# A change to a kernel

A Trainium2 kernel in raw Bass. Each change is traced through the code before it is run; then its result is given, and at the end why.

## The inputs

From the reference program:

~~~python
D_MODEL = 1024
BATCH = 1
SEQ = 1024
DEPTH = 2
DEC_BATCH = 8
DEC_SEQ = 4
PAST_LEN = 256
PAGE_SIZE = 128
N_MIXERS = 2
N_CONV_LAYERS = (DEPTH + 1) // 2
N_ATTN_LAYERS = DEPTH // 2
N_HEADS = 16
HEAD_DIM = D_MODEL // N_HEADS
CONV_WIDTH = 3
D_FF = 2816
Q_BLOCK = 128
NORM_EPS = 1e-6
SB_BIAS_MEAN = -6.0
kernel_name = "hybrid_shortconv_stickbreaking_convffn_step"
_drawn_inputs = setup_inputs
def setup_inputs(seed: int = 0) -> dict:
    key = jax.random.key(seed)
    ks = jax.random.split(key, 24)
    n_pages = PAST_LEN // PAGE_SIZE
    n_used = DEC_BATCH * n_pages
    n_pool = (5 * n_used + 3) // 4
    nrm = jax.random.normal
    f32 = jnp.float32
    d, w = D_MODEL, CONV_WIDTH
    perm = jax.random.permutation(ks[0], n_pool)[:n_used]
    page_table = perm.reshape(DEC_BATCH, n_pages).astype(jnp.int32)
    return {
        "x_prompt": nrm(ks[1], (BATCH, SEQ, d), f32),
        "x_sample": nrm(ks[2], (DEC_BATCH, DEC_SEQ, d), f32),
        "cache_k": nrm(ks[3], (N_ATTN_LAYERS, n_pool, PAGE_SIZE, N_HEADS, HEAD_DIM), f32),
        "cache_v": nrm(ks[4], (N_ATTN_LAYERS, n_pool, PAGE_SIZE, N_HEADS, HEAD_DIM), f32),
        "state_conv": nrm(ks[5], (N_CONV_LAYERS, DEC_BATCH, w - 1, d), f32),
        "state_ffn": nrm(ks[6], (DEPTH, DEC_BATCH, w - 1, D_FF), f32),
        "page_table": page_table,
        "norm_mix": 1.0 + 0.02 * nrm(ks[7], (DEPTH, d), f32),
        "norm_ffn": 1.0 + 0.02 * nrm(ks[8], (DEPTH, d), f32),
        "norm_final": 1.0 + 0.02 * nrm(ks[9], (d,), f32),
        "w_sc_in": nrm(ks[10], (N_CONV_LAYERS, d, 3 * d), f32) * d ** -0.5,
        "w_sc_dw": nrm(ks[11], (N_CONV_LAYERS, w, d), f32) * w ** -0.5,
        "w_sc_out": nrm(ks[12], (N_CONV_LAYERS, d, d), f32) * d ** -0.5,
        "w_qkv": nrm(ks[13], (N_ATTN_LAYERS, d, 3 * d), f32) * d ** -0.5,
        "w_o": nrm(ks[14], (N_ATTN_LAYERS, d, d), f32) * d ** -0.5,
        "sb_bias": SB_BIAS_MEAN + 0.5 * nrm(ks[19], (N_ATTN_LAYERS, N_HEADS), f32),
        "w_ffn_up": nrm(ks[15], (DEPTH, d, 2 * D_FF), f32) * d ** -0.5,
        "w_ffn_dw": nrm(ks[16], (DEPTH, w, D_FF), f32) * w ** -0.5,
        "b_ffn_dw": 0.01 * nrm(ks[17], (DEPTH, D_FF), f32),
        "w_ffn_down": nrm(ks[18], (DEPTH, D_FF, d), f32) * D_FF ** -0.5,
    }
def setup_inputs(seed=0):
    import zlib
    import numpy as np
    out = dict(_drawn_inputs(seed))
    spreads = {}
    factors = {'norm_final': 8.123,
     'sb_bias': 29.728,
     'b_ffn_dw': 8.0,
     'cache_k': 8.0,
     'cache_v': 8.0,
     'w_o': 8.0}
    for name, (base, spread) in spreads.items():
        noise = np.random.default_rng([zlib.crc32(name.encode()), seed]).standard_normal(out[name].shape)
        drawn = base * np.exp(spread * noise) if base else spread * noise
        out[name] = __import__('jax').numpy.asarray(drawn.astype(out[name].dtype))
    for name, factor in factors.items():
        out[name] = (out[name] * factor).astype(out[name].dtype)
    return out
~~~

## The kernel

This version passes the check below. Parts that the changes do not touch are left out, as marked.

~~~python
import concourse.bass as bass
from concourse import mybir
from contextlib import ExitStack
P = 128
D = 1024
KC = D // P
SEQ = 1024
NB, NT = 8, 4
NS = NB * NT
T = SEQ + NS
TJ = 3
TW = T // TJ
# ... lines 13 to 16 left out
PAGES, PG = 2, 128
PAST = PAGES * PG
EPS = 1e-6
MASKED = -1e30
N_SC_IN, N_SC_OUT, N_FFN, N_QKV, N_WO = 3 * KC, KC, 3 * FC, 3 * KC, KC
# ... lines 22 to 24 left out
T_QKV = T_FFN0 + N_FFN
T_WO = T_QKV + N_QKV
T_FFN1 = T_WO + N_WO
N_TILES = T_FFN1 + N_FFN
RAW, SPLIT = 2, 3
# ... lines 30 to 63 left out
RING, QUAD_BANK, MEAN_BANK = 6, 6, 7
WARM = 9
RING_BANK = [3, 4, 5, 0, 1, 2]
FIRST_BANK = RING_BANK + [0, 1, 2]
# ... lines 68 to 74 left out
STEPS = QT
# ... lines 76 to 79 left out
CHUNKS = 3 * TJ
PER_HEAD = 2 * STEPS
# ... lines 82 to 104 left out
def build(nc, x_in, weights, taps_sc, taps_ffn, state_sc, state_ffn, gains, bias_heads, bias_rows,
          cache_k, cache_v, pages, mask_new, ident_in, ident_b_in,
# ... lines 107 to 109 left out
    ds = bass.ds
    ctx = ExitStack()
    with ctx:
# ... lines 113 to 116 left out
        top = [base]
        def at(offset, name, shape, dt):
            return nc.alloc_sbuf_tensor_at(name, shape, dt, offset=offset)
        def size(shape, dt):
            n = 1
            for d in shape[1:]:
                n *= d
            return -(-n * (2 if dt == bf16 else 4) // 32) * 32
        def sb(name, shape, dt=f32):
            t = at(top[0], name, shape, dt)
            top[0] += size(shape, dt)
            assert top[0] <= base + arena, name
            return t
        x = sb("x", [P, KC, T])
        h_at = top[0]
# ... lines 132 to 137 stand in the diff
        mean = sb("mean", [P, P])
        ident = sb("ident", [P, P])
        ident_b = sb("ident_b", [P, P], bf16)
        new_b = sb("new_b", [P, NB // 2, NS], bf16)
        gain = sb("gain", [P, 5, KC])
        tap_sc = sb("tap_sc", [P, KC, CW + 1])
        tap_ffn = sb("tap_ffn", [P, 2 * FC, CW + 1])
        st_sc = sb("st_sc", [P, KC, NB, CW - 1])
        st_ffn = sb("st_ffn", [P, 2 * FC, NB, CW - 1])
        new_sc = sb("new_sc", [P, KC, (1 + NB) * (CW - 1)])
# ... lines 148 to 153 left out
        page_row = sb("page_row", [1, NB * PAGES], i32)
        rstd = sb("rstd", [P, T])
        overlay = top[0]
        mixed = sb("mixed", [P, KC, T])
        after_mixed = top[0]
        ext = [sb(f"ext{n}", [P, T + CW - 1]) for n in range(2)]
        smp = [sb(f"smp{n}", [P, NB, CW - 1 + NT]) for n in range(2)]
        y = [sb(f"y{n}", [P, T]) for n in range(2)]
        square = [sb(f"square{n}", [P, T]) for n in range(2)]
        total = sb("total", [P, T])
        c_gate = [sb(f"c_gate{n}", [P, T]) for n in range(2)]
        new_ffn = sb("new_ffn", [P, FC, (1 + NB) * (CW - 1)])
        rstd2 = total
        quad = sb("quad", [P, TW])
        after_ffn = top[0]
        top[0] = overlay
        a_hi = sb("a_hi", [P, 2, 2, T], f32r)
        a_lo = sb("a_lo", [P, 2, 2, T], f32r)
        assert top[0] == after_mixed
        q_s = sb("q_s", [P, KC, NS])
# ... lines 174 to 179 stand in the diff
        v_t = sb("v_t", [P, T])
        v_rows = sb("v_rows", [P, QT, P])
        w_second = [sb(f"w_second{h}", [P, 4, P]) for h in range(2)]
        sample_at = top[0]
        top[0] = base
        beta = [[sb(f"beta{n}{h}", [P, SEQ]) for h in range(2)] for n in range(2)]
        keep = [sb(f"keep{h}", [P, SEQ]) for h in range(2)]
        prod = sb("prod", [P, SEQ + 1])
        w_first = [sb(f"w_first{h}", [P, 4, P]) for h in range(2)]
        assert top[0] <= h_at
# ... lines 190 to 203 stand in the diff
        out = [bank[0], bank[1]]
        spare = bank[2]
        def result(s):
            return out[s][:, :, 0:TW]
        score = [out[1][:, 0:2, :].rearrange("p a b -> p (a b)"), spare[:, :, :].rearrange("p a b -> p (a b)")]
        def wide(t):
            return t.rearrange("p (a b) -> p a b", a=TJ)
# ... lines 211 to 215 left out
        attended = out[0][:, 1, :]
# ... lines 217 to 221 left out
        sample_bank = out[0][:, 0, :]
        def page_k(n):
            return pages_at[n // 2][:, :, 2 * PG * (n % 2):2 * PG * (n % 2) + 2 * PG]
# ... lines 225 to 230 left out
        def sem(name):
            return ctx.enter_context(nc.semaphore(name))
        raw_loaded = [sem(f"raw_loaded{n}") for n in range(RAW)]
        w_high = sem("w_high")
        w_split = sem("w_split")
# ... lines 236 to 266 left out
        lin_taken = sem("lin_taken")
# ... lines 268 to 270 left out
        k_stored = sem("k_stored")
# ... lines 272 to 291 left out
        v_ready = sem("v_ready")
        scored = sem("scored")
        beta_done = sem("beta_done")
        keep_done = sem("keep_done")
        scanned = sem("scanned")
        weighed = sem("weighed")
        turn_done = sem("turn_done")
# ... lines 299 to 304 stand in the diff
        s_set = sem("s_set")
        s_scored = sem("s_scored")
        s_beta = sem("s_beta")
        s_keep = sem("s_keep")
        s_scan = sem("s_scan")
        s_weighed = sem("s_weighed")
        s_turned = sem("s_turned")
        s_wt = sem("s_wt")
        s_full = sem("s_full")
        s_vturned = sem("s_vturned")
        s_vnew = sem("s_vnew")
# ... lines 316 to 319 left out
        def store_y(engine, half):
            for j in range(TJ):
                for q in (half, half + 2):
# ... lines 323 to 330 left out
        def _(sp):
            def load_tile(n, slot):
                sp.wait_ge(w_split, n + 1)
                sp.dma_start(raw[slot][:, :], weights[ds(n, 1), :, :].rearrange("o p n -> p (o n)")).then_inc(raw_loaded[slot], 16)
            sp.sem_inc(w_split, RAW)
            load_tile(0, 0)
            for f in range(1, KC, 2):
                sp.dma_start(x[:, f, tokens(0)], x_in[f, :, tokens(0)]).then_inc(x_loaded[f], 16)
            for j in range(1, TJ):
                for g in range(2):
                    rows = slice(g * KC // 2, (g + 1) * KC // 2)
                    sp.dma_start(x[:, rows, tokens(j)],
                                 x_in[rows, :, tokens(j)].rearrange("f p t -> p f t")).then_inc(x_rest[j - 1][g], 16)
                if j == 1:
                    load_tile(1, 1)
            sp.dma_start(tap_sc[:, :, :], taps_sc).then_inc(consts, 16)
            sp.dma_start(st_sc[:, :, :, :], state_sc).then_inc(state_loaded, 16)
            sp.dma_start(page_row[:, :], pages).then_inc(page_ids, 16)
            sp.dma_start(tap_ffn[:, :, :], taps_ffn).then_inc(consts, 16)
            sp.dma_start(ident[:, :], ident_in).then_inc(consts, 16)
            sp.dma_start(ident_b[:, :], ident_b_in).then_inc(consts, 16)
            for n in range(2, UNROLL):
                load_tile(n, n % RAW)
            sp.dma_start(new_b[:, :, :], mask_new).then_inc(consts, 16)
            sp.dma_start(bias_h[:, 0, :], bias_heads).then_inc(consts, 16)
            sp.dma_start(bias_r[:, 0:1], bias_rows).then_inc(consts, 16)
            sp.dma_start(st_ffn[:, :, :, :], state_ffn).then_inc(state_loaded, 16)
            early = T_WO - 2
            assert early % UNROLL == 0
            with sp.Fori(1, early // UNROLL) as i:
                for u in range(UNROLL):
                    load_tile(i * UNROLL + u, u % RAW)
            sp.wait_ge(page_ids, 16)
            def page(n, g):
                return sp.value_load(page_row[0:1, n * PAGES + g:n * PAGES + g + 1],
                                     min_val=0, max_val=cache_k.shape[0] - 1)
# ... lines 367 to 394 stand in the diff
                sp.dma_start(x[:, f, :], x_spill[f, :, :]).then_inc(x_back, 16)
            load_tile(T_WO + 3, (T_WO + 3) % RAW)
            early = T_WO + 4
            rest = N_TILES - early
            with sp.Fori(0, rest // UNROLL) as i:
                for u in range(UNROLL):
                    load_tile(i * UNROLL + (early + u), u % RAW)
            for n in range(rest - rest % UNROLL, rest):
                load_tile(early + n, n % RAW)
            store_y(sp, 0)
        @block.gpsimd
        def _(pool):
            def split_tile(n, slot, ring, nth):
# ... lines 408 to 412 left out
                nc.gpsimd.tensor_tensor(w_lo[ring][:, :], raw[slot][:, :], w_hi[ring][:, :].bitcast(f32),
                                        ALU.subtract).then_inc(w_split, 1)
            pool.sem_inc(w_used, SPLIT - 1)
            pool.wait_ge(raw_loaded[0], 16)
            for half in range(2):
                cols = slice(half * D // 2, (half + 1) * D // 2)
                nc.gpsimd.tensor_copy(w_hi[0][:, cols], raw[0][:, cols]).then_inc(first_high, 1)
                pool.wait_ge(first_high, half + 1)
                nc.gpsimd.tensor_tensor(w_lo[0][:, cols], raw[0][:, cols], w_hi[0][:, cols].bitcast(f32),
                                        ALU.subtract).then_inc(w_split if half else first_half, 1)
            pool.wait_ge(w_split, RAW + 1)
            pool.wait_ge(second_low, 1)
            pool.sem_inc(w_split, 1)
            pool.sem_inc(w_high, 2)
            for n in range(2, UNROLL):
                split_tile(n, n % RAW, n % SPLIT, n // RAW + 1)
            with pool.Fori(1, N_TILES // UNROLL) as i:
                for u in range(UNROLL):
                    split_tile(i * UNROLL + u, u % RAW, u % SPLIT, i * (UNROLL // RAW) + (u // RAW + 1))
            for n in range(N_TILES - N_TILES % UNROLL, N_TILES):
                split_tile(n, n % RAW, n % SPLIT, n // RAW + 1)
# ... lines 434 to 440 left out
        def _(pe):
            def three(o, w, c0, hi, lo, first, last, counts=False):
                mm = nc.tensor.matmul(o, w_hi[w][:, c0:c0 + P], hi, start=first, stop=False)
                if counts:
                    mm.then_inc(w_used, 1)
# ... lines 446 to 456 left out
            def linear(tile, ring, s, fill, midway=None):
                pe.wait_ge(w_split, tile + (RAW + 1))
                pe.wait_ge(taken[s], fill + 1)
                for k in range(KC):
                    for j in range(TJ):
                        mm = three(out[s][:, j, 0:TW], ring, k * P, h_hi[:, k, tokens(j)],
# ... lines 463 to 465 left out
                mm.then_inc(full[s], 1)
            def first_linear(tile, s, fill, h_base):
                pe.wait_ge(w_split, tile + (RAW + 1))
                pe.wait_ge(taken[s], fill + 1)
                for j in range(TJ):
                    for k in range(KC):
                        pe.wait_ge(h_ready, h_base + j * KC + k + 1)
                        mm = three(out[s][:, j, 0:TW], tile % SPLIT, k * P, h_hi[:, k, tokens(j)],
                                   h_lo[:, k, tokens(j)], k == 0, k == KC - 1, k == j == 0)
                mm.then_inc(full[s], 1)
            def opening_tile():
                pe.wait_ge(taken[1], FREE["sc_in"][1] + 1)
                for j in range(TJ):
                    for k in range(KC + 1):
                        o = out[1][:, j, 0:TW]
                        if k < KC:
# ... lines 482 to 484 left out
                            mm = nc.tensor.matmul(o, w_hi[0][:, k * P:k * P + P], h_hi[:, k, tokens(j)], start=k == 0, stop=False)
                            if j == k == 0:
                                mm.then_inc(w_used, 1)
                        if k:
# ... lines 489 to 493 left out
                            if j == 0 and k == KC // 2 + 1:
                                pe.wait_ge(w_split, RAW + 1)
                            mm = nc.tensor.matmul(o, w_lo[0][:, c0:c0 + P], h_hi[:, k - 1, tokens(j)], start=False, stop=k == KC)
                mm.then_inc(full[1], 1)
            def second_tile():
                pe.wait_ge(second_high, 1)
                pe.wait_ge(taken[0], FREE["sc_in"][0] + 1)
                for j in range(TJ):
                    mm = nc.tensor.matmul(out[0][:, j, 0:TW], w_hi[1][:, 0:P], h_hi[:, 0, tokens(j)], start=True, stop=False)
                    if j == 0:
                        mm.then_inc(w_used, 1)
# ... lines 505 to 508 left out
                for k in range(1, KC):
                    for j in range(TJ):
                        mm = three(out[0][:, j, 0:TW], 1, k * P, h_hi[:, k, tokens(j)],
# ... lines 512 to 516 left out
                mm.then_inc(full[0], 1)
            def last_linear(tile, s, fill):
                pe.wait_ge(w_split, tile + (RAW + 1))
                pe.wait_ge(taken[s], fill + 1)
                for j in range(TJ):
                    for k in range(KC):
                        mm = three(out[s][:, j, 0:TW], tile % SPLIT, k * P, h_hi[:, k, tokens(j)],
                                   h_lo[:, k, tokens(j)], k == 0, k == KC - 1, k == j == 0)
                    mm.then_inc(block_full, 1)
# ... lines 526 to 545 left out
            def down(tile, ring0, k0, name, trip, slot, group, early_release):
# ... lines 547 to 550 left out
                for f, kk in order:
                    s = (k0 + f + 1) % 2
                    if f == 0:
                        pe.wait_ge(w_split, tile + (RAW + 1 + kk))
# ... lines 555 to 557 left out
                    for j in range(TJ):
                        mm = three(out[s][:, j, 0:TW], (ring0 + kk) % SPLIT, f * P,
# ... lines 560 to 562 left out
                    if kk == 1:
                        mm.then_inc(full[s], 1)
            def last_down(tile, name_after, group, base, nth, mean_after):
                def half(c, kk):
# ... lines 567 to 569 left out
                pe.wait_ge(w_split, tile + (RAW + 1))
# ... lines 571 to 575 left out
                pe.wait_ge(w_split, tile + (RAW + 2))
                pe.wait_ge(a_ready, group * 2 + 4)
                for c in range(BLOCKS):
# ... lines 579 to 585 left out
                    half(c, 1).then_inc(block_full, 1)
# ... lines 587 to 591 left out
            def sum_four(nth, n):
# ... lines 593 to 595 left out
                for g in range(4):
                    mm = nc.tensor.matmul(projected(QUAD_BANK)[32 * g:32 * g + 32, :], mean[:, 0:32], square_of(nth, 4 * n + g),
                                          start=n % 2 == 0, stop=n % 2 == 1, skip_group_check=True)
                mm.then_inc(quads, 1)
# ... lines 600 to 640 left out
            def scores(count, s, par):
                i, width = TILE[s], WIDTH[s]
                pe.wait_ge(keep_done, count(PER_HEAD, 2 * s + 2))
                for n0 in range(0, width, 512):
                    n1 = min(n0 + 512, width)
                    for h in range(2):
                        rows = slice(DH * h, DH * h + DH)
                        mm = nc.tensor.matmul(score[h][:, n0:n1], q_t[par][rows, i * P:(i + 1) * P],
                                         k_t[par][rows, n0:n1], start=True, stop=True)
                        if n1 == width:
                            mm.then_inc(scored, 1)
            def project(count, n, bank_n, chunks=range(KC), h_base=None):
                w, j = n // TJ, n % TJ
                ring = (T_QKV + w) % SPLIT
                for k in chunks:
                    if k == 0 and j == 0:
                        pe.wait_ge(w_split, count(3, T_QKV + w + (RAW + 1)))
                    if h_base is not None:
                        pe.wait_ge(h_ready, h_base + j * KC + k + 1)
                    o = late if bank_n is None else projected(bank_n)
                    mm = three(o, ring, k * P, h_hi[:, k, j * TW:(j + 1) * TW],
                               h_lo[:, k, j * TW:(j + 1) * TW], k == 0, k == KC - 1, (j, k) == USED_AT[w])
                    if k == KC - 1:
                        mm.then_inc(lin_full, 1)
            def turn(count, s, u):
                for h in range(2):
                    if u == 0:
                        pe.wait_ge(weighed, count(PER_HEAD, 2 * s + h + 2))
                    if u == 1:
                        pe.wait_ge(first_copied, count(PER_HEAD, 2 * s + h + 1 + FIRST_0))
                    elif s == 0:
                        pe.wait_ge(v_ready, count(2, 2))
                    elif WIDE[s - 1]:
                        pe.wait_ge(second_copied, count(PER_SECOND, second_done(s - 1) - 1 + h))
                    else:
                        pe.wait_ge(first_copied, count(PER_HEAD, 2 * (s - 1) + h + 1 + FIRST_0))
                    for b in blocks(s, u):
                        mm = nc.tensor.transpose(turned_to(s, h, 4 * P)[:, (b - 4 * u) * P:(b - 4 * u + 1) * P],
                                                 beta[s % 2][h][:, b * P:(b + 1) * P], ident[:, :])
                    mm.then_inc(turn_done, 1)
            def turn_v(count):
                pe.wait_ge(lin_taken, count(CHUNKS, CHUNKS))
                pe.wait_ge(first_copied, count(PER_HEAD, FIRST_0))
                for b in range(QT):
                    mm = nc.tensor.transpose(turned[b // 4][:, b % 4 * P:(b % 4 + 1) * P],
                                             v_t[:, b * P:(b + 1) * P], ident[:, :])
                mm.then_inc(v_turned, 1)
            def values(count, s, u, new_values=False):
                i = TILE[s]
                if u == 0:
                    pe.wait_ge(first_copied, count(PER_HEAD, 2 * s + 2 + FIRST_0))
                    if new_values and s == 0:
                        pe.wait_ge(s_vnew, 2)
                    if s == 0:
                        pe.wait_ge(att_out, count(2, OUT_0))
                    elif s == 4:
# ... lines 697 to 700 left out
                for b in blocks(s, u):
                    for h in range(2):
                        cols = slice(DH * h, DH * h + DH)
                        mm = nc.tensor.matmul(attended[cols, i % 4 * P:(i % 4 + 1) * P], v_rows[:, b, cols],
                                              w[h][:, b - 4 * u, :], start=b == 0, stop=b == i)
                mm.then_inc(pv_done, 1)
            def attend(count, after, par):
                for s in range(STEPS):
                    if s + 1 < STEPS:
                        scores(count, s + 1, par)
                    else:
                        pe.wait_ge(lin_taken, after(CHUNKS, 2 * TJ))
# ... lines 713 to 717 left out
                    if ahead:
                        pe.wait_ge(lin_taken, after(CHUNKS, s))
# ... lines 720 to 723 left out
                    elif WIDE[s]:
                        if not ahead:
                            pe.wait_ge(lin_taken, after(CHUNKS, s))
# ... lines 727 to 729 left out
                    else:
                        pe.wait_ge(lin_taken, after(CHUNKS, s))
# ... lines 732 to 736 left out
            for n in range(CHUNKS):
                if n < RING:
                    pe.wait_ge(block_taken, TAKEN_FFN0 + BLOCKS - RING + n + 1)
                else:
                    pe.wait_ge(lin_taken, n - TJ + 1)
                project(first, n, FIRST_BANK[n], h_base=H_QKV if n < TJ else None)
                if n == 0:
                    fold_mean(2, 1)
                    pair_of_sums(2, 2)
                if n == 1:
                    fold_mean(2, 2)
                if n == 2 * TJ:
                    pe.wait_ge(lin_taken, 2 * TJ)
# ... lines 750 to 776 stand in the diff
                        for g in range(2):
                            c, r = cc + g * KC // 2, 64 * b + 32 * g
                            nc.tensor.matmul(sample_bank[r:r + 32, PAST:PAST + NS], q_rows[:, c * P + r:c * P + r + 32],
                                             k_s[:, c, :], start=cc == 0, stop=False, skip_group_check=True)
                nc.tensor.matmul(sample_bank[:, PAST:PAST + NS], ident_b[:, :], new_b[:, bp, :], start=False,
                                 stop=True, skip_group_check=True).then_inc(s_scored, 1)
            def sample_turn(bp):
                pe.wait_ge(s_weighed, bp + 1)
                for g in range(PAGES):
                    nc.tensor.transpose(sample_bank[:, g * P:(g + 1) * P], beta_s[:, g * P:(g + 1) * P], ident[:, :])
                nc.tensor.transpose(sample_bank[0:NS, PAST:PAST + P], beta_s[:, PAST:PAST + NS],
                                    ident[:, :]).then_inc(s_turned, 1)
            def sample_values(bp):
                pe.wait_ge(s_wt, bp + 1)
                for r in range(0, P, 32):
                    g = r // 32 % 2
                    nc.tensor.matmul(sample_bank[r:r + 32, :], w_ts[0:NS, PAGES, r:r + 32],
                                     v_new[:, 512 * g:512 * g + 512], start=True, stop=False, skip_group_check=True)
                for b in range(2):
                    pe.wait_ge(page_v_in[2 * (bp % 2) + b], (bp // 2 + 1) * 32)
                for page in range(PAGES):
                    for r in range(0, P, 32):
                        b, g = r // 64, r // 32 % 2
                        mm = nc.tensor.matmul(sample_bank[r:r + 32, :], w_ts[:, page, r:r + 32],
                                              page_v(2 * (bp % 2) + b, page)[:, g, :], start=False,
                                              stop=page == PAGES - 1, skip_group_check=True)
                mm.then_inc(s_full, 1)
            def sample_out(bp):
                pe.wait_ge(s_o_rows, bp + 1)
                for cc in range(KC // 2):
                    mm = nc.tensor.transpose(sample_bank[:, cc * P:(cc + 1) * P], o_rows[:, cc * P:(cc + 1) * P], ident[:, :])
                mm.then_inc(s_o_turned, 1)
            def attend_last(count):
                for s in range(STEPS):
                    bp = s // 2
# ... lines 812 to 819 stand in the diff
                        sample_turn(bp)
                    elif s:
                        sample_out(bp - 1)
# ... lines 823 to 830 stand in the diff
                sample_out(NB // 2 - 1)
            attend_last(pair_count(KC - 1))
            tiles_of("wo", T_WO, H_WO)
            ffn(1)
            sum_four(4, QUADS - 1)
            fold_mean(4, 2)
        @block.scalar
        def _(act):
            def act_op(o, i, func=ACT.Copy, **kw):
                return nc.scalar.activation(o, i, func, **kw)
# ... lines 841 to 844 left out
            def high(nth, f, j):
                act_op(h_hi[:, f, tokens(j)], x[:, f, tokens(j)], scale=gain[:, nth, f:f + 1]).then_inc(h_high, 1)
            def square_block(nth, f, j, nth_square):
                if nth_square >= 2:
                    act.wait_ge(summed, SUM_BASE[nth] + nth_square - 1)
                act_op(square[f % 2][:, tokens(j)], x[:, f, tokens(j)], ACT.Square).then_inc(squared, 1)
            def square_in_ring(nth, c):
                if c >= SQUARE_RING:
                    act.wait_ge(quads, QUADS * (nth // 2) + (c - SQUARE_RING) // 4 + 1)
                act_op(square_of(nth, c), x[:, c % KC, tokens(c // KC)], ACT.Square).then_inc(squared, 1)
            def copy_sums(nth, j):
# ... lines 856 to 858 left out
                act_op(quad[:, :], projected(QUAD_BANK)).then_inc(quad_copied, 1)
            def root(nth, j, n):
                act.wait_ge(mean_full, TJ * nth + j + 1)
                act_op(total[:, tokens(j)], projected(n), ACT.Sqrt, bias=eps[:, 0:1]).then_inc(root_made, 1)
# ... lines 863 to 865 left out
            def copy_gate(m):
# ... lines 867 to 870 left out
                act_op(wide(c_gate[n][:, :]), result(s)).then_inc(taken[s], 1)
            def first_norm():
                act.preload_act_table(ACT.Sqrt)
                for j in range(TJ):
# ... lines 875 to 877 left out
                    if j == 1:
                        act.wait_ge(raw_loaded[1], 16)
                        act_op(w_hi[1][:, :], raw[1][:, :]).then_inc(second_high, 1)
# ... lines 881 to 890 left out
            def norm_of_projection(nth, name, base):
                act.preload_act_table(ACT.Sqrt)
                for f in range(KC - 1):
# ... lines 894 to 897 left out
                    act_op(square[f % 2][:, :], x[:, f, :], ACT.Square).then_inc(squared, 1)
# ... lines 899 to 919 left out
            def final_norm():
                act.preload_act_table(ACT.Sqrt)
                for c in range(BLOCKS):
# ... lines 923 to 925 left out
                    if f >= Y_BY_DVE[j]:
                        act_op(y_rows[:, f, tokens(j)], x[:, f, tokens(j)], scale=gain[:, 4, f:f + 1]).then_inc(y_gained, 1)
# ... lines 928 to 933 left out
            def split_mixed(ready, begun=0):
                for j in range(TJ):
                    for f in range(begun if j == 0 else 0, KC):
                        ready(f, j)
                        act_op(h_hi[:, f, tokens(j)], mixed[:, f, tokens(j)]).then_inc(h_high, 1)
            def split_early(chunks):
                act.wait_ge(s_scored, NB // 2)
                for f in chunks:
                    act_op(h_hi[:, f, tokens(0)], mixed[:, f, tokens(0)]).then_inc(h_high, 1)
            def samples(m, par, states, kept):
                tokens = ext[par][:, CW - 1 + SEQ:CW - 1 + T].rearrange("p (b t) -> p b t", t=NT)
                act_op(smp[par][:, :, CW - 1:], tokens).then_inc(smp_full, 1)
                act_op(smp[par][:, :, 0:CW - 1], states).then_inc(smp_full, 1)
                act_op(kept[:, 0:CW - 1], ext[par][:, SEQ:SEQ + CW - 1]).then_inc(smp_full, 1)
                act_op(kept[:, CW - 1:].rearrange("p (b t) -> p b t", t=CW - 1),
                       tokens[:, :, NT - CW + 1:]).then_inc(smp_full, 1)
            def ffn_chunk(m, par, chunk, layer, k, trip, slot, group):
# ... lines 951 to 959 left out
                act_op(y[par][:, :], y[par][:, :], ACT.Silu, bias=bias_now[par][:, :]).then_inc(silued, 1)
# ... lines 961 to 964 left out
                act_op(a_hi[:, slot, par, :], y[par][:, :]).then_inc(a_high, 1)
# ... lines 966 to 983 left out
            act_op(bias_h[:, 1, :], bias_h[:, 0, :], scale=-1.0).then_inc(negated, 1)
            act_op(bias_r[:, 1:2], bias_r[:, 0:1], scale=-1.0).then_inc(negated, 1)
# ... lines 986 to 994 left out
            def mixed_ready(f, j):
                if f == 0:
                    act.wait_ge(block_full, B_SC_IN + j + 1)
                elif f == KC - 1:
# ... lines 999 to 1009 left out
            def new_tokens(count, dst, src, copied):
                act_op(dst[:, ds(count(1, 0), 1), :].rearrange("p o t -> p (o t)"), src[:, SEQ:T]).then_inc(copied, 1)
            def bias_of(count, par):
                act_op(bias_pair[par][:, :, :], bias_h[:, :, ds(count(2, 0), 2)]).then_inc(pair_bias_set, 1)
                act.wait_ge(pair_bias_set, count(1, 1))
            def store_k(count, par):
                act.wait_ge(lin_taken, count(CHUNKS, TJ))
                act.dma_start(k_out[ds(count(1, 0), 1), :, :].rearrange("o p t -> p (o t)"),
                              k_t[par][:, :]).then_inc(k_stored, 16)
                new_tokens(count, k_s, k_t[par], k_copied)
            def keep_q(count, par):
                act.wait_ge(lin_taken, count(CHUNKS, 2 * TJ))
                new_tokens(count, q_s, q_t[par], q_copied)
            def store_v(count):
                act.wait_ge(lin_taken, count(CHUNKS, CHUNKS))
                act.dma_start(v_out[ds(count(1, 0), 1), :, :].rearrange("o p t -> p (o t)"),
                              v_t[:, :]).then_inc(v_stored, 16)
                new_tokens(count, v_s, v_t, v_copied)
            def sigmoids(count, s, par, heads=range(2)):
                for h in heads:
                    width = WIDTH[s]
                    act.wait_ge(scored, count(PER_HEAD, 2 * s + h + 1))
                    before = s - 2
                    act.wait_ge(turn_done, count(PER_TURN, turns(before, int(WIDE[before]), h) + TURN_0))
                    act_op(beta[s % 2][h][:, 0:width], score[h][:, 0:width], ACT.Sigmoid,
                           bias=bias_pair[par][:, 0, h:h + 1]).then_inc(beta_done, 1)
                    act.wait_ge(scanned, count(PER_HEAD, 2 * s + h + 1))
                    act_op(keep[h][:, 0:width], score[h][:, 0:width], ACT.Sigmoid, scale=-1.0,
                           bias=bias_pair[par][:, 1, h:h + 1]).then_inc(keep_done, 1)
            def copy_first(count, s):
                n = len(blocks(s, 0))
                act.wait_ge(pv_done, count(PER_VALUES, values_done(s - 1, 0) + VALUES_0))
                for h in range(2):
                    act.wait_ge(turn_done, count(PER_TURN, turns(s, 0, 1 if s == STEPS - 1 else h) + TURN_0))
                    act_op(w_first[h][:, 0:n, :].rearrange("p a b -> p (a b)"),
                           turned_to(s, h, n * P)).then_inc(first_copied, 1)
            def copy_second(count, s):
                n = len(blocks(s, 1))
                act.wait_ge(pv_done, count(PER_VALUES, values_done(s - 1 if s else 3 - STEPS, 1) + VALUES_0))
                for h in range(2):
                    act.wait_ge(turn_done, count(PER_TURN, turns(s, 1, h) + TURN_0))
                    act_op(w_second[h][:, 0:n, :].rearrange("p a b -> p (a b)"),
                           turned[h][:, 0:n * P]).then_inc(second_copied, 1)
            def take_attended(count, s, u, half):
                act.wait_ge(pv_done, count(PER_VALUES, values_done(s, u) + VALUES_0))
                act_op(mixed[:, ds(count(1, 0), 1), 512 * half:512 * half + 512].rearrange("p o t -> p (o t)"),
                       attended).then_inc(att_out, 1)
            def attend(count, after, par):
                for s in range(STEPS):
# ... lines 1059 to 1064 left out
                    else:
                        if s + 1 < STEPS:
                            sigmoids(count, s + 1, par)
                        elif after is not None:
# ... lines 1069 to 1083 left out
            first = pair_count(0)
            store_k(first, 0)
            keep_q(first, 0)
            bias_of(first, 0)
            act.wait_ge(x_spilled, 16 * KC)
            sigmoids(first, 0, 0)
            with act.Fori(0, (KC - 2) // 2) as i:
# ... lines 1091 to 1100 stand in the diff
                    act.wait_ge(s_turned, bp)
                z = sample_bank[:, 0:PAST + NS]
                act_op(beta_s[:, :], z, ACT.Sigmoid, bias=bias_r[:, 0:1]).then_inc(s_beta, 1)
                act_op(keep_s[:, :], z, ACT.Sigmoid, scale=-1.0, bias=bias_r[:, 1:2]).then_inc(s_keep, 1)
            def sample_copy(bp):
                act.wait_ge(s_turned, bp + 1)
                if bp:
                    act.wait_ge(s_full, bp)
                act_op(w_ts[:, 0:PAGES, :].rearrange("p a b -> p (a b)"), sample_bank[:, 0:PAST])
                act_op(w_ts[0:NS, PAGES, :], sample_bank[0:NS, PAST:PAST + P]).then_inc(s_wt, 1)
            def sample_rows(bp):
                act.wait_ge(s_full, bp + 1)
                if bp:
                    act.wait_ge(s_o_turned, bp)
                act_op(o_rows[:, :], sample_bank).then_inc(s_o_rows, 1)
            def attend_last(count):
                for s in range(STEPS):
                    bp = s // 2
                    if s == 0:
                        store_v(count)
                    elif WIDE[s - 1]:
                        copy_second(count, s - 1)
# ... lines 1123 to 1129 stand in the diff
                        split_early(range(3))
# ... lines 1131 to 1136 stand in the diff
                        sample_rows(bp)
                    else:
                        sample_sigmoids(bp)
                take_attended(count, STEPS - 1, 0, 0)
            attend_last(pair_count(KC - 1))
            def attended_all(f, j):
                if j == 0:
                    act.wait_ge(att_out, 2 * KC + OUT_0)
                elif f == 0 and j == 1:
                    act.wait_ge(s_full, NB // 2)
                elif f == 0:
                    act.wait_ge(s_out, NB // 2)
# ... lines 1149 to 1155 left out
            act.wait_ge(k_stored, 16 * KC + 16)
            act.wait_ge(v_stored, 16 * KC)
        @block.vector
        def _(dve):
# ... lines 1160 to 1164 left out
            dve.sem_inc(k_stored, 16)
# ... lines 1166 to 1173 left out
            V.memset(mean[:, :], 1.0 / D).then_inc(made, 1)
# ... lines 1175 to 1319 left out
            V.tensor_copy(edge[:, SEQ - P:SEQ], ident[:, :]).then_inc(edge_set, 1)
# ... lines 1321 to 1361 left out
            def take(count, n, par, reuse):
                j = n % TJ
                block = slice(j * TW, (j + 1) * TW)
                if reuse is not None and n == 0:
                    dve.wait_ge(k_stored, reuse(16, 16))
# ... lines 1367 to 1372 left out
                bank_n = 0 if reuse is not None else FIRST_BANK[n]
                o = late if reuse is not None and n == CHUNKS - 1 else projected(bank_n)
                dve.wait_ge(lin_full, count(CHUNKS, n + 1))
                if n // TJ == 1:
                    V.scalar_tensor_tensor(q_t[par][:, block], projected(bank_n), DH ** -0.5, rstd[:, block],
                                           ALU.mult, ALU.mult).then_inc(lin_taken, 1)
                else:
                    dst = k_t[par] if n < TJ else v_t
                    V.tensor_tensor(dst[:, block], o, rstd[:, block], ALU.mult).then_inc(lin_taken, 1)
            def copy_v(count):
                dve.wait_ge(v_turned, count(1, 1))
                for n in range(2):
                    V.tensor_copy(v_rows[:, 4 * n:4 * n + 4, :].rearrange("p a b -> p (a b)"),
                                  turned[n]).then_inc(v_ready, 1)
            def weigh(count, s, h):
                n, width, w = 2 * s + h, WIDTH[s], beta[s % 2][h]
                dve.wait_ge(beta_done, count(PER_HEAD, n + 1))
                dve.wait_ge(keep_done, count(PER_HEAD, n + 3))
                dve.wait_ge(weighed, count(PER_HEAD, n + 1))
                V.tensor_tensor_scan(prod[:, SEQ - 1:SEQ - width:-1], keep[h][:, width - 1:0:-1],
                                     edge[:, SEQ - 1:SEQ - width:-1], 0.0, ALU.mult, ALU.add).then_inc(scanned, 1)
                dve.wait_ge(scanned, count(PER_HEAD, n + 3))
                V.tensor_tensor(w[:, 0:width], w[:, 0:width], prod[:, SEQ - width + 1:SEQ + 1],
                                ALU.mult).then_inc(weighed, 1)
            def attend(count, after, par, clear=False):
                for s in range(STEPS):
                    if s:
                        take(after, s - 1, 1 - par, count)
                    if s == 0:
                        copy_v(count)
                    if s == 5 and clear:
                        V.memset(q_rows[:, :], 0.0).then_inc(made, 1)
# ... lines 1405 to 1420 left out
            for n in range(2, CHUNKS - 2):
# ... lines 1422 to 1426 left out
            for n in range(CHUNKS - 2, CHUNKS):
# ... lines 1428 to 1433 left out
            def sample_q(bp):
                if bp:
                    dve.wait_ge(s_scored, bp)
                else:
                    dve.wait_ge(q_copied, KC + 1)
                for h in range(2):
                    rows = slice(DH * h, DH * h + DH)
                    o = q_rows[rows, :].rearrange("p (c r) -> p c r", c=KC)[:, :, 0:P]
# ... lines 1442 to 1445 left out
            def sample_weigh(bp):
# ... lines 1447 to 1450 left out
                n, back = PAST + NS, keep_s[:, PAST + NS - 1:0:-1]
                V.tensor_tensor_scan(prod_s[:, n - 1:0:-1], back, back, 1.0, ALU.mult, ALU.bypass).then_inc(s_scan, 1)
                dve.wait_ge(s_scan, bp + 1)
                V.tensor_tensor(beta_s[:, 0:n - 1], beta_s[:, 0:n - 1], prod_s[:, 1:n], ALU.mult).then_inc(s_weighed, 1)
            def sample_take(bp):
                dve.wait_ge(s_o_turned, bp + 1)
                for h in range(2):
                    rows = slice(DH * h, DH * h + DH)
                    o = mixed[rows, :, SEQ + bp * 2 * NT:SEQ + (bp + 1) * 2 * NT].rearrange("p (g c) (b t) -> p c b g t", g=2, b=2)
                    r = sample_bank[rows, :].rearrange("p (c b g r) -> p c b g r", c=KC // 2, b=2, g=2)
                    for c in range(KC // 2):
                        last = V.tensor_copy(o[:, c, :, :, :], r[:, c, :, :, 8 * c + 4 * h:8 * c + 4 * h + NT])
                last.then_inc(s_out, 1)
            def attend_last(count):
# ... lines 1465 to 1473 stand in the diff
                    if s + 1 < STEPS:
                        weigh(count, s + 1, 0)
                        weigh(count, s + 1, 1)
                    if s % 2 == 0:
                        sample_weigh(bp)
                split_mixed(H_WO, 0, range(KC - 1))
                sample_take(NB // 2 - 1)
# ... lines 1481 to 1486 left out
            dve.wait_ge(k_stored, 16 * KC + 16)
# ... lines 1488 to 1495 left out
def kernel(**inputs):
# ... lines 1497 to 1508 left out
    tokens = np.concatenate([a["x_prompt"].reshape(SEQ, D), a["x_sample"].reshape(NS, D)])
# ... lines 1510 to 1512 left out
    def ffn(layer):
        hidden = np.arange(FC)
        up = tiles(a["w_ffn_up"][layer], np.stack([hidden, FC + hidden], 1).ravel())
        down = a["w_ffn_down"][layer].reshape(FC, P, D)
# ... lines 1517 to 1524 left out
    taps_sc = np.concatenate([a["w_sc_dw"][0], np.zeros((1, D), np.float32)])
    taps_ffn = np.concatenate([a["w_ffn_dw"], a["b_ffn_dw"][:, None, :]], 1)
    bf16 = ml_dtypes.bfloat16
    row, new = np.arange(P)[:, None, None], np.arange(NS)[None, None, :]
    sample = 2 * np.arange(NB // 2)[None, :, None] + row // (P // 2)
    mask_new = np.where((new // NT == sample) & (new % NT < row % NT), 0.0, MASKED).astype(bf16)
    pool = a["cache_k"].shape[1]
    arrays = {
        "x_in": tokens.T.reshape(KC, P, T),
# ... lines 1534 to 1537 left out
        "state_ffn": by_features(a["state_ffn"]).transpose(0, 2, 1, 3, 4).reshape(P, 2 * FC, NB, CW - 1),
# ... lines 1539 to 1541 left out
        "cache_k": a["cache_k"][0].reshape(pool, PG, KC, P).transpose(0, 3, 2, 1),
        "cache_v": a["cache_v"][0].reshape(pool, PG, D),
        "pages": a["page_table"].reshape(1, NB * PAGES),
# ... lines 1545 to 1549 left out
    outs = {"y_out": (KC, P, T), "k_out": (KC, P, T), "v_out": (KC, P, T),
            "conv_out": (P, KC, (1 + NB) * (CW - 1)), "ffn_out": (2, P, FC, (1 + NB) * (CW - 1))}
# ... lines 1552 to 1557 left out
    def by_tokens(v):
        v = v.reshape(D, T).T
# ... lines 1560 to 1562 left out
    v_p, v_s = by_tokens(got["v_out"])
    def states(v):
        v = v.transpose(2, 1, 0).reshape((1 + NB) * (CW - 1), -1)
# ... lines 1566 to 1573 left out
~~~

## The check

Each version is built for the chip and then run in the instruction-level simulator with its race detector on. The run must end, and the outputs must be finite and agree with the reference within bounds. A version can fail by a data race, a semaphore race, a deadlock, NaN or inf, wrong values, a read of memory that it has not written, or a refusal by the build. The simulator fills memory that was never written with NaN and refuses most reads of bytes that still belong to an earlier tile.

## Change 1, to the kernel above

~~~diff
--- before.py
+++ after.py
@@ -132,6 +132,7 @@
         h_hi = sb("h_hi", [P, KC, T], f32r)
         h_lo = sb("h_lo", [P, KC, T], f32r)
         h_end = top[0]
+        raw_at = top[0]
         raw = [sb(f"raw{n}", [P, D]) for n in range(RAW)]
         w_hi = [sb(f"w_hi{n}", [P, D], f32r) for n in range(SPLIT)]
         w_lo = [sb(f"w_lo{n}", [P, D], f32r) for n in range(SPLIT)]
@@ -174,6 +175,11 @@
         k_s = sb("k_s", [P, KC, NS])
         v_s = sb("v_s", [P, KC, NS])
         after_s = top[0]
+        o_rows = sb("o_rows", [P, D // 2])
+        beta_s = sb("beta_s", [P, PAST + NS])
+        keep_s = sb("keep_s", [P, PAST + NS])
+        prod_s = sb("prod_s", [P, PAST + NS])
+        w_ts = sb("w_ts", [P, PAGES + 1, P])
         q_t_at = top[0]
         q_t = [sb(f"q_t{n}", [P, T]) for n in range(2)]
         k_t = [sb(f"k_t{n}", [P, T]) for n in range(2)]
@@ -190,14 +196,12 @@
         pages_at = [at(h_at, "pages_hi", [P, KC, T], f32), at(h_at + size([P, KC, T], f32), "pages_lo", [P, KC, T], f32)]
         top[0] = sample_at
         q_rows = sb("q_rows", [P, KC * (P + 2 * NT)])
-        v_new = at(q_t_at, "v_new", [NS, D], f32)
-        o_rows = sb("o_rows", [P, D // 2])
-        beta_s = sb("beta_s", [P, PAST + NS])
-        keep_s = sb("keep_s", [P, PAST + NS])
-        prod_s = sb("prod_s", [P, PAST + NS])
-        w_ts = sb("w_ts", [P, PAGES + 1, P])
         edge = sb("edge", [P, SEQ])
         assert top[0] - size([P, SEQ], f32) >= after_ffn
+        v_new = at(raw_at, "v_new", [NS, D], f32)
+        apart = [size([P, T], f32) * 2, after_s - (overlay + (KC - 1) * size([P, T], f32))]
+        first_at = [q_t_at, after_s - apart[1]]
+        first_k = [at(first_at[b], f"first_k{b}", [P, 2, apart[b] // 4], f32) for b in range(2)]
         y_rows = at(h_at, "y_rows", [P, KC, T], f32)
         x_spill = nc.dram_tensor("x_spill", (KC, P, T), f32, kind="Internal").ap()
         bank = [ctx.enter_context(nc.psum_tensor(f"bank{n}", [P, 3 if n < 2 else 2, 512], f32)) for n in range(3)]
@@ -299,6 +303,7 @@
         first_copied = sem("first_copied")
         second_copied = sem("second_copied")
         pv_done = sem("pv_done")
+        first_k_in = [sem(f"first_k_in{b}") for b in range(2)]
         page_k_in = [sem(f"page_k_in{n}") for n in range(4)]
         page_v_in = [sem(f"page_v_in{n}") for n in range(4)]
         page_ids = sem("page_ids")
@@ -367,28 +372,45 @@
             def round_ids(bp):
                 return [page(n, g) for n in (2 * bp, 2 * bp + 1) for g in range(PAGES)]
             first_ids = round_ids(0)
-            for n in range(early, T_WO + 3):
+            for n in range(early, T_WO + 2):
                 load_tile(n, n % RAW)
-            for bp in range(NB // 2):
-                ids = round_ids(bp) if bp else first_ids
-                if bp == 0:
-                    sp.wait_ge(lin_taken, CHUNKS * KC - 1)
-                if bp >= 2:
-                    sp.wait_ge(s_scored, bp - 1)
+            sp.wait_ge(lin_taken, CHUNKS * (KC - 1))
+            for b in (1, 0):
+                if b == 0:
+                    sp.wait_ge(scored, PER_HEAD * (KC - 1))
+                    sp.wait_ge(k_stored, 16 * KC + 16)
+                for g in range(PAGES):
+                    sp.dma_start(first_k[b][:, g, 0:KC * PG].rearrange("p (c t) -> p c t", c=KC),
+                                 cache_k[ds(first_ids[2 * b + g], 1), :, :, :].rearrange("o p c t -> p (o c) t")).then_inc(first_k_in[b], 16)
+            def load_keys(bp, ids):
                 for b in range(2):
                     n = 2 * (bp % 2) + b
                     for g in range(PAGES):
                         sp.dma_start(page_k(n)[:, :, g * PG:(g + 1) * PG],
                                      cache_k[ds(ids[2 * b + g], 1), :, :, :].rearrange("o p c t -> p (o c) t")).then_inc(page_k_in[n], 16)
-                if bp == 0:
-                    sp.wait_ge(lin_taken, CHUNKS * KC)
-                if bp >= 2:
-                    sp.wait_ge(s_full, bp - 1)
+            def load_values(bp, ids):
                 for b in range(2):
                     n = 2 * (bp % 2) + b
                     for g in range(PAGES):
                         sp.dma_start(page_v(n, g), cache_v[ds(ids[2 * b + g], 1), :, :].rearrange("o p (a n) -> p (o a) n", a=2)
                                      ).then_inc(page_v_in[n], 16)
+            second_ids = round_ids(1)
+            sp.wait_ge(lin_taken, CHUNKS * KC - 1)
+            load_keys(1, second_ids)
+            sp.wait_ge(lin_taken, CHUNKS * KC)
+            load_values(0, first_ids)
+            load_values(1, second_ids)
+            ids = round_ids(2)
+            load_keys(2, ids)
+            sp.wait_ge(s_full, 1)
+            load_values(2, ids)
+            ids = round_ids(3)
+            sp.wait_ge(s_scored, 2)
+            load_keys(3, ids)
+            sp.wait_ge(s_full, 2)
+            load_values(3, ids)
+            sp.wait_ge(s_full, NB // 2)
+            load_tile(T_WO + 2, (T_WO + 2) % RAW)
             sp.wait_ge(x_spilled, 16 * KC)
             sp.wait_ge(pv_done, PER_VALUES * KC + VALUES_0)
             for f in range(KC):
@@ -750,27 +772,33 @@
                     scores(first, 0, 0)
             for pair in range(KC - 1):
                 attend(pair_count(pair), pair_count(pair + 1), pair % 2)
-            def turn_new():
+            def turn_new(half):
                 pe.wait_ge(v_copied, KC)
                 pe.wait_ge(att_out, 2 * (KC - 1) + OUT_0)
-                for c in range(KC):
-                    to = (sample_bank, attended)[c // 4]
-                    mm = nc.tensor.transpose(to[0:NS, c % 4 * P:(c % 4 + 1) * P], v_s[:, c, :], ident[:, :])
+                if half:
+                    pe.wait_ge(s_vnew, half)
+                for c in range(KC // 2):
+                    mm = nc.tensor.transpose(attended[0:NS, c * P:(c + 1) * P], v_s[:, half * KC // 2 + c, :], ident[:, :])
                 mm.then_inc(s_vturned, 1)
             def sample_scores(bp):
                 if bp:
                     pe.wait_ge(s_out, bp)
                 else:
-                    pe.wait_ge(s_vnew, 1)
+                    pe.wait_ge(lin_taken, CHUNKS * KC)
                 pe.wait_ge(s_set, bp + 1)
                 for b in range(2):
-                    pe.wait_ge(page_k_in[2 * (bp % 2) + b], (bp // 2 + 1) * 32)
+                    if bp:
+                        pe.wait_ge(page_k_in[2 * (bp % 2) + b], (bp // 2 + bp % 2) * 32)
+                    else:
+                        pe.wait_ge(first_k_in[b], 32)
                 for cc in range(KC // 2):
                     for b in range(2):
                         for g in range(2):
                             c, r = cc + g * KC // 2, 64 * b + 32 * g
-                            nc.tensor.matmul(sample_bank[r:r + 32, 0:PAST], q_rows[:, c * P + r:c * P + r + 32],
-                                             page_k(2 * (bp % 2) + b)[:, c, :],
+                            z, k = sample_bank[r:r + 32, 0:PAST], page_k(2 * (bp % 2) + b)[:, c, :]
+                            if bp == 0:
+                                z, k = z.rearrange("p (g t) -> p g t", g=PAGES), first_k[b][:, :, c * PG:(c + 1) * PG]
+                            nc.tensor.matmul(z, q_rows[:, c * P + r:c * P + r + 32], k,
                                              start=cc == 0, stop=cc == KC // 2 - 1, skip_group_check=True)
                 for cc in range(KC // 2):
                     for b in range(2):
@@ -812,8 +840,9 @@
                     if s + 1 < STEPS:
                         scores(count, s + 1, 1)
                     if s == 0:
+                        sample_scores(0)
                         turn_v(count)
-                        turn_new()
+                        turn_new(0)
                     elif WIDE[s - 1]:
                         values(count, s - 1, 1)
                     if s % 2:
@@ -823,8 +852,10 @@
                     turn(count, s, 0)
                     if s % 2:
                         sample_values(bp)
+                    elif s:
+                        sample_scores(bp)
                     else:
-                        sample_scores(bp)
+                        turn_new(1)
                     values(count, s, 0, True)
                     if WIDE[s]:
                         turn(count, s, 1)
@@ -1091,10 +1122,10 @@
                 for q in range(2):
                     attend(pair_count(i, q), pair_count(i, q + 1), q)
             attend(pair_count(KC - 2), pair_count(KC - 1), 0)
-            def copy_new():
-                act.wait_ge(s_vturned, 1)
-                for n, bank_n in enumerate((sample_bank, attended)):
-                    act_op(v_new[:, 512 * n:512 * n + 512], bank_n[0:NS, :]).then_inc(s_vnew, 1)
+            def copy_new(half):
+                act.wait_ge(w_split, T_WO + RAW + 1)
+                act.wait_ge(s_vturned, half + 1)
+                act_op(v_new[:, 512 * half:512 * half + 512], attended[0:NS, :]).then_inc(s_vnew, 1)
             def sample_sigmoids(bp):
                 act.wait_ge(s_scored, bp + 1)
                 if bp:
@@ -1123,7 +1154,7 @@
                     if s + 1 < STEPS:
                         sigmoids(count, s + 1, 1)
                     if s == 0:
-                        copy_new()
+                        copy_new(0)
                     if s == 4:
                         take_attended(count, 3, 1, 1)
                     if s == STEPS - 1:
@@ -1131,6 +1162,8 @@
                     if s % 2:
                         sample_copy(bp)
                     copy_first(count, s)
+                    if s == 0:
+                        copy_new(1)
                     if s == STEPS - 1:
                         split_early(range(3, KC - 1))
                     if s % 2:
@@ -1465,9 +1498,9 @@
                 for s in range(STEPS):
                     bp = s // 2
                     if s == 0:
-                        copy_v(count)
                         dve.wait_ge(made, 6)
                         sample_q(0)
+                        copy_v(count)
                     elif s % 2 == 0:
                         sample_take(bp - 1)
                         sample_q(bp)
~~~

### Trace

1. Hunks in order.
- `raw_at` records the address of `raw[0]`.
- `o_rows`, `beta_s`, `keep_s`, `prod_s`, `w_ts` move to `after_s`; `q_t`, `k_t`, `v_t`, `v_rows`, `w_second`, `q_rows`, `edge` shift up.
- `v_new` moves onto `raw[0]`; `first_k[0]` is new at `q_t_at`, `first_k[1]` at `mixed[:, 7]`.
- New semaphores `first_k_in[0..1]`.
- SP: round 0 keys go to `first_k`; page loads unrolled; tile `T_WO + 2` deferred behind `s_full >= 4`.
- PE: `turn_new(half)` writes only `attended`; `sample_scores(0)` waits on `lin_taken`, `first_k_in`; new `page_k_in` counts.
- PE `attend_last`: `sample_scores(0)` first, `turn_new(1)` after `turn(0, 0)`.
- ACT: `copy_new(half)` twice, behind a `w_split` wait.
- DVE: `sample_q(0)` moves before `copy_v`.

2. Geometry. One `[P, T]` fp32 row is 1056·4 = 4224 B. `apart[0]` = 8448. `after_s` = overlay + 8·4224 + 3·1024 = overlay + 36864, so `apart[1]` = 36864 − 29568 = 7296 B, 1824 elements.
- `first_k[0][:, 0, 0:1024]` lies in `q_t[0]`; `[:, 1, 0:1024]` starts 8448 B later, in `k_t[0]`.
- `first_k[1][:, 0, 0:1024]` is the first 4096 B of `mixed[:, 7]`, ending before `q_s`; `[:, 1, 0:1024]` starts at `after_s`, over `o_rows` (2048), `beta_s` (1152) and 896 B of `keep_s`. `prod_s` starts 4352 B in and is untouched.
The same tensors are allocated, so the total is unchanged; `edge` stays last and its assert sees the same address. Both addresses are multiples of 32. The matmul operands `[128, 2, 128]` fp32 into `[32, 2, 128]` of one bank step along the partition only.

3. Can `first_k[1]` overwrite live data? It is issued after `lin_taken >= 63`. The region is `a_lo` of FFN 0, last read by PE matmuls that precede every projection; the Trainium skill, "TensorE: Matmul & The Clock Gate", states that matmuls start and end in program order, so `lin_full` and then `lin_taken` follow them. Later writers: `take_attended` of pair 7 writes `mixed[:, 7]` behind `pv_done`, from matmuls issued after `sample_scores(0)`; `sample_sigmoids(0)` waits `s_scored >= 1`, and `sample_weigh` rewrites `beta_s` only after it; `sample_rows(0)` waits `s_full >= 1`. Each writer is behind the reads.

4. Can `first_k[0]` overwrite `q_t[0]`, `k_t[0]` while pair 6 (par 0) still uses them? Readers:
- PE scores: `sigmoids` waits `count(16, 2s+h+1)`, so no offset; pair 6 ends at 96 + 16 = 112 = `PER_HEAD * 7`. Met by the SP wait.
- `k_out` DMA: `k_stored` begins at 16; 144 needs all 8 stores, pair 7's included.
- ACT copies `new_tokens` read `src[:, SEQ:T]`, bytes 4096..4224 of each row; the DMA writes bytes 0..4096 only, so these are disjoint.
- DVE writes to par 0 end at `lin_taken` 60, before the 63 of the first wait.
Can 144 be circular? `store_k` of pair 7 waits `lin_taken >= 66` inside pair 6's `attend`; its weight tiles are loaded before this wait. PE needs `first_k_in` only in `attend_last`. No cycle arises through these lines.

5. `page_k_in` by hand. Slots 2, 3: `load_keys(1)` gives 32, PE bp=1 waits (0+1)·32 = 32; `load_keys(3)` gives 64, bp=3 waits (1+1)·32 = 64. Slots 0, 1: only `load_keys(2)`, 32; bp=2 waits (1+0)·32 = 32. `load_keys(3)` waits `s_scored >= 2`, raised after bp=1's wait and reads, so 32 cannot be filled by later increments. Slots 0, 1 lie in `pages_at[0]`, over `h_hi`; `load_keys(2)` is issued after `lin_taken >= 72`, all projections done. `page_v_in` keeps 32/64 with `s_full >= 1`, `>= 2` before the reloads. `page_v`'s layout is left out.

6. `v_new` on `raw[0]`. T_WO: 24 + 8 + 66 + 24 with D_FF/128 = 22 gives 122, even, so tile 122 and 124 use `raw[0]`. `w_split` starts at 2 and reaches n + 3 after tile n is split; `copy_new` waits `T_WO + 3` = 125, the split of tile 122, whose `tensor_tensor` is the last reader. Can tile 122 be split before any `wo` matmul? The ring wait in `split_tile` is left out. The printed counts: `w_used` starts at 2 and ticks once in each tile, for the QKV tiles at `USED_AT[w]`, so the ring slot of tile n−3 is free for tile n once tile n−2 has ticked; tile 120 is the Q tile of pair 7, begun in pair 6. The old code also issued `load_tile(124)`, needing `w_split >= 125`, before any page load, so 125 arrives before the samples. The next write of `raw[0]` is tile 124 behind `s_full >= 4`, after the last `v_new` read in `sample_values(3)`. Tile 123 on `raw[1]` loads early; `tiles_of("wo")` runs after `attend_last`, so the deferral blocks nothing earlier.

7. `sample_bank` loses its old gate. `sample_scores(0)` used to wait `s_vnew >= 1`; it now waits `lin_taken >= 72`. The bank is `out[0][:, 0]`, `projected(0)`, read by DVE `take`; all 72 takes are done at that count. Can 72 be reached before DVE's `attend_last`? `attend` takes chunks 0..6 at s = 1..7; the remainder is in left-out lines. In the old order DVE's first act in `attend_last` was `copy_v`, waiting `v_turned`, which `turn_v` raises only after `lin_taken >= count(9, 9)` = 72, so all takes precede `attend_last` on DVE. The first matmuls per quadrant carry `start=cc == 0`, and the flags and the output elements are unchanged, so the written-bits behave as before.

8. `sample_q(0)` before `copy_v`. It waits `made >= 6` and `q_copied >= 9`; `keep_q` needs `lin_taken >= 69`, earlier. PE order: `sample_scores(0)` needs `s_set >= 1`, then `turn_v`; DVE now raises `s_set` before waiting on `v_turned`, which matches. `q_rows` was cleared at s = 5 with `made`.

9. `attended` reuse. `turn_new(0)` waits `att_out >= 14 + OUT_0`. `copy_new(0)` waits `s_vturned >= 1`, reads, raises `s_vnew` 1; `turn_new(1)` waits `s_vnew >= 1`; `copy_new(1)` waits `s_vturned >= 2`; `values(0, 0, True)` waits `s_vnew >= 2`. ACT at s = 0: `sigmoids(1)` needs `scores(1)`, issued first on PE; `copy_new(0)`; `copy_first(0)` needs `turn(0, 0)`, which precedes `turn_new(1)`; `copy_new(1)`; `sample_sigmoids(0)`. `turn(0, 0)` needs `v_ready` from `copy_v`, reachable. Both halves of `v_new` are complete before `sample_values(0)`, which follows `values(0)` on PE. Columns `half*4 + c` land at `v_new[:, 512*half + 128c]`, as before. ACT's read of `attended` and PE's write of `sample_bank` are different banks.

10. Values. `first_k[b][:, :, c*PG:(c+1)*PG]` yields page g, chunk c, in order (g t), equal to the old `page_k(n)[:, c, :]` order, with ids `2*b + g`.

11. Weighing. No cycle, unmet count or unordered overlap follows from the printed lines. The riskiest new access is the DMA into `first_k[0]` over `q_t[0]` and `k_t[0]`, closed by `sp.wait_ge(scored, PER_HEAD * (KC - 1))` and `sp.wait_ge(k_stored, 16 * KC + 16)`; next is `v_new` on `raw[0]`, closed by `act.wait_ge(w_split, T_WO + RAW + 1)` and `sp.wait_ge(s_full, NB // 2)`. The forecast is a pass.

Verdict before the run: it passes the check (chance of passing: 77 in 100).

### Result

The version passed the check. It also gave the right result on a Trainium2 chip.

## Why change 1 passed

A near version read memory that it had not written, or went out of bounds:

~~~text
RuntimeError: Attempt to read data for sbuf tensor first_k0_126 (id: 84) accessed memory that's potentially conflicting with
  - first_page00_128 (line 119, 
~~~

From that version to this one:

~~~diff
--- before.py
+++ after.py
@@ -203,6 +203,4 @@
         first_at = [q_t_at, after_s - apart[1]]
         first_k = [at(first_at[b], f"first_k{b}", [P, 2, apart[b] // 4], f32) for b in range(2)]
-        first_page = [[at(first_at[b] + g * apart[b], f"first_page{b}{g}", [P, KC, PG], f32) for g in range(PAGES)]
-                      for b in range(2)]
         y_rows = at(h_at, "y_rows", [P, KC, T], f32)
         x_spill = nc.dram_tensor("x_spill", (KC, P, T), f32, kind="Internal").ap()
@@ -306,4 +304,5 @@
         second_copied = sem("second_copied")
         pv_done = sem("pv_done")
+        first_k_in = [sem(f"first_k_in{b}") for b in range(2)]
         page_k_in = [sem(f"page_k_in{n}") for n in range(4)]
         page_v_in = [sem(f"page_v_in{n}") for n in range(4)]
@@ -382,6 +381,6 @@
                     sp.wait_ge(k_stored, 16 * KC + 16)
                 for g in range(PAGES):
-                    sp.dma_start(first_page[b][g][:, :, :],
-                                 cache_k[ds(first_ids[2 * b + g], 1), :, :, :].rearrange("o p c t -> p (o c) t")).then_inc(page_k_in[b], 16)
+                    sp.dma_start(first_k[b][:, g, 0:KC * PG].rearrange("p (c t) -> p c t", c=KC),
+                                 cache_k[ds(first_ids[2 * b + g], 1), :, :, :].rearrange("o p c t -> p (o c) t")).then_inc(first_k_in[b], 16)
             def load_keys(bp, ids):
                 for b in range(2):
@@ -789,5 +788,8 @@
                 pe.wait_ge(s_set, bp + 1)
                 for b in range(2):
-                    pe.wait_ge(page_k_in[2 * (bp % 2) + b], (bp // 2 + 1) * 32)
+                    if bp:
+                        pe.wait_ge(page_k_in[2 * (bp % 2) + b], (bp // 2 + bp % 2) * 32)
+                    else:
+                        pe.wait_ge(first_k_in[b], 32)
                 for cc in range(KC // 2):
                     for b in range(2):
~~~

The easiest place to break was the new key buffer `first_k`, which overlays bytes held by other tensors and is read through a strided view. The deciding rule is the check's, and the message shows it: most reads, a matmul operand's among them, are refused while the bytes still belong to another tensor's name. In the near version SP's DMA wrote `first_page[b][g][:, :, :]`, a second allocation at `first_at[b] + g * apart[b]`. The message names a read of `first_k0_126` in conflict with `first_page00_128`, and the only read of `first_k` is the matmul operand `first_k[b][:, :, c * PG:(c + 1) * PG]` in `sample_scores(0)`. The passing version drops the alias and writes `first_k[b][:, g, 0:KC * PG].rearrange("p (c t) -> p c t", c=KC)`, so writer and reader share one name. The read touches only elements 0 to 1023 of each `g` row, exactly those written, and never the gap up to `apart[b] // 4` (2112 and 1824 elements). It follows `pe.wait_ge(first_k_in[b], 32)`, which needs both page DMAs at 16 each.

The alias named the same addresses, so this refusal is bookkeeping of the checker; no chip run of the near version is shown. The diff also mends a second hazard that the message does not report. The near version counted the round 0 loads and `load_keys(2, ids)` on the same `page_k_in[b]`, with no wait on `s_scored` between them. The Trainium skill, "DMA: Bandwidth & Descriptors", states that a later DMA on a shared semaphore can fill the count before the earlier one has landed. `first_k_in` separates the two. The overwrite of `q_t[0]` and `k_t[0]` stays behind `scored >= 112` and `k_stored >= 144`.

The trace in hindsight. Steps 1 and 3 are false in part, and neither changed the verdict. Step 1 says `edge` shifts up, but the five moved tensors lay before it already, so it keeps its address, as step 2 says. Step 3 calls the region of `first_k[1]` `a_lo`, which holds only for `g = 0`; the `g = 1` row starts at `after_s`, 3072 B past `after_mixed`, over `ext[0]` and `ext[1]`, whose earlier users the trace did not check. Steps 2, 4 and 10 decided it: step 2 placed the DMA in `first_k[b][:, g, 0:1024]`, step 10 matched the read to the same tensor and order, step 4 closed the overwrite. The trace never named the one-name condition that the near version broke, though its quotes satisfy it. Resting on left-out lines: step 3 (the readers of `a_lo`), step 5 (`page_v`'s layout, initial counts), step 6 (the ring wait in `split_tile`, the `w_used` tick of the QKV tiles at `USED_AT[w]`, `FC` taken as 22 for T_WO = 122), step 7 (the last takes, `projected(0)`), step 8 (`s_set`, `made`). The pass settles these for the simulated run: no deadlock and no race.

To carry over. When a change overlays a new SBUF tensor on reused bytes, check that the DMA writes through the same tensor name that the reader uses, and that the read view covers only the written elements.
